# Two-layer sequence-mixing network with a dense and an expert feed-forward

A Trainium2 kernel in raw Bass, and a series of changes to it. Each change is traced through the code, then its result is given.

The kernel runs two layers: mixing branches of convolution and gating, a feed-forward (dense in layer 0, eight experts in layer 1) and a gated per-layer input. `sp` streams weight slots of 32 blocks through the six positions of `ring`; `pe` multiplies them into PSUM, with banks 0 to 3 rotating for the dense projections, while `dve` evacuates the banks, `act` applies the table functions and `pool` prepares constants and stores results. Semaphores order everything: `landed` and `slots_used` guard the ring, `acc_ready` and `acc_evac` guard the rotating banks, and further named semaphores guard the other buffers. The experts run as units of at most `CAP` gathered tokens, and a second set of units, loaded by its own loop in `sp`, runs when `flag` shows that an expert holds more than `CAP` tokens.

## The inputs

The reference program's inputs, by name, type and shape:

~~~text
x_prompt: float32 [1, 256, 1024]
x_sample: float32 [8, 1, 1024]
state_conv_a: float32 [2, 8, 2, 384]
state_conv_c: float32 [2, 8, 30, 384]
p_prompt: float32 [2, 1, 256, 256]
p_sample: float32 [2, 8, 1, 256]
g_mix: float32 [2, 1024]
w_in: float32 [2, 1024, 2432]
w_conv_a: float32 [2, 3, 384]
w_s: float32 [2, 4, 128, 128]
b_s: float32 [2, 4, 128]
g_ln_b: float32 [2, 256]
b_ln_b: float32 [2, 256]
w_conv_c: float32 [2, 31, 384]
b_conv_c: float32 [2, 384]
g_ln_c: float32 [2, 384]
b_ln_c: float32 [2, 384]
g_out: float32 [2, 1024]
w_o: float32 [2, 1024, 1024]
g_ffn: float32 [2, 1024]
w_ff_gate: float32 [1, 1024, 2816]
w_ff_up: float32 [1, 1024, 2816]
w_ff_down: float32 [1, 2816, 1024]
w_router: float32 [1, 1024, 8]
w_ex_gate: float32 [1, 8, 1024, 2048]
w_ex_up: float32 [1, 8, 1024, 2048]
w_ex_down: float32 [1, 8, 2048, 1024]
g_ple: float32 [2, 1024]
w_ple_gate: float32 [2, 1024, 1024]
w_ple_proj: float32 [2, 256, 1024]
g_final: float32 [1024]
~~~

## The kernel

This version passes the check below. Parts that the changes do not touch are left out, as marked.

~~~python
from contextlib import ExitStack
import concourse.bass as bass
from concourse import mybir
F32 = mybir.dt.float32
I32 = mybir.dt.int32
ALU = mybir.AluOpType
ACT = mybir.ActivationFunctionType
AX_X = mybir.AxisListType.X
P = 128
D_MODEL, SEQ, DEPTH, NB = 1024, 256, 2, 8
HEAD = 64
D_A, D_B = 3 * D_MODEL // 8, D_MODEL // 4
D_C = D_MODEL - D_A - D_B
TAPS_A, TAPS_C = 3, 31
D_PLE, D_FF, N_EXP, D_EXP = 256, 11 * D_MODEL // 4, 8, 2 * D_MODEL
EPS = 1e-6
T = SEQ + NB
KD = D_MODEL // P
CA, CB, CC = D_A // P, D_B // P, D_C // P
NHEAD = D_B // HEAD
CHUNKS = SEQ // P
KF, KE, KP = D_FF // P, D_EXP // P, D_PLE // P
TT = CHUNKS + 1
TOKS = [P] * CHUNKS + [NB]
CAP = 96
ROUNDS = -(-T // CAP)
UNITS = ROUNDS * N_EXP
WBLOCKS = 32
RING = 6
PRE_MOE = (2 * (KD * (3 * CA + 2 * CB + 2 * CC) + KP * KD + KD * KD) + 3 * KF * KD + KD * KD) // WBLOCKS
UNIT_SLOTS = 3 * KE * KD // WBLOCKS
GU_SLOTS = 2 * KE * KD // WBLOCKS
TAIL_SLOTS = KD * KD // WBLOCKS
SLOTS = PRE_MOE + N_EXP * UNIT_SLOTS + TAIL_SLOTS
assert UNIT_SLOTS % RING == 0
PAR = {}
_at = 0
for _name, _n in (("g_mix", KD), ("g_ln_b", CB), ("b_ln_b", CB), ("b_conv_c", CC), ("g_ln_c", CC),
                  ("b_ln_c", CC), ("g_out", KD), ("g_ffn", KD), ("g_ple", KD), ("g_final", KD),
                  ("w_conv_a", CA * TAPS_A), ("w_conv_c", CC * TAPS_C), ("b_s", CB * P), ("w00", CB),
                  ("w_sT", NHEAD * P), ("w_router", KD * N_EXP)):
    PAR[_name] = (_at, _n)
    _at += _n
NPAR = _at
NST_A, NST_C = CA * NB * (TAPS_A - 1), CC * NB * (TAPS_C - 1)
N_ZC, N_ZAB = 2 * CC, 3 * CA + 2 * CB
BASE = []
_at = 0
for _l in range(DEPTH):
    _b = {}
    for _name, _n in (("zc", N_ZC), ("zab", N_ZAB), ("pp", KD), ("wo", KD),
                      ("ff", 2 * KF if _l == 0 else 0), ("down", KD if _l == 0 else 0), ("ple", KD)):
        _b[_name] = _at
        _at += _n
    BASE.append(_b)
BANKS = 4
def build(nc, wstream, x_in, p_in, par_in, state_in, y_out, a_prompt, a_sample, c_prompt, c_sample, v_sample):
    with ExitStack() as ctx:
        def sb(name, shape, dt=F32):
            return ctx.enter_context(nc.sbuf_tensor(name, shape, dt))
        def sem(name):
            return ctx.enter_context(nc.semaphore(name))
        ring = sb("ring", [P, RING, WBLOCKS, P])
        h = sb("h", [P, KD, T])
        gh = sb("gh", [P, KD, T])
# ... lines 66 to 104 left out
        GT = rstd2
# ... lines 106 to 108 left out
        def cut(*shape):
            n = 1
            for k in shape:
                n *= k
            v = small[:, _s[0]:_s[0] + n]
            _s[0] += n
            return v if len(shape) == 1 else v.rearrange(
                "p (a b) -> p a b", b=shape[1]) if len(shape) == 2 else v.rearrange(
                "p (a b c) -> p a b c", b=shape[1], c=shape[2])
# ... lines 118 to 132 left out
        bank = [ctx.enter_context(nc.psum_tensor(f"bank{i}", [P, 512], F32)) for i in range(8)]
        def col(l, name, i=0):
            o = PAR[name][0] + i
            return par[:, l, o:o + 1]
        def cols(l, name):
            o, n = PAR[name]
            return par[:, l, o:o + n]
# ... lines 140 to 151 left out
        L = [{n: sem(f"{n}_{l}") for n in (
            "gh_mix", "sq_mix", "ms_mix", "root_mix", "sigmoid_zc", "glu", "gelu", "taps",
            "mean_b", "xc_b", "sq_b", "var_b", "root_b", "rs_b", "ln_b", "vt", "vtok", "mixed",
            "mean_c", "xc_c", "sq_c", "var_c", "root_c", "rs_c", "y_c", "y_a", "y_b", "ys_sq",
# ... lines 156 to 158 left out
        F = {n: sem(n) for n in ("ms_fin", "root_fin", "y_fin", "normed", "turned", "ntok", "logits",
                                 "exp_in", "exp_out", "member", "ranks")}
        M = [{n: sem(f"{n}_{k}") for n in (
            "onehot", "gated", "gathered", "xg", "gu_ready", "silu", "gu_free", "gt_turned", "gt", "down",
            "yT", "y_turned", "ytok", "sc_ready", "sc_free")} for k in ("moe", "over")]
        block = ctx.enter_context(nc.Block())
        @block.sync
        def _(sp):
            sp.dma_start(h[:, :, :], x_in).then_inc(x_loaded, 16)
            def layer_inputs(l):
                sp.dma_start(par[:, l, :], par_in[l]).then_inc(loaded[l], 16)
                sp.dma_start(sta[:, l], state_in[l, :, 0:NST_A].rearrange(
                    "p (c b k) -> p c b k", c=CA, b=NB)).then_inc(loaded[l], 16)
                sp.dma_start(stc[:, l], state_in[l, :, NST_A:NST_A + NST_C].rearrange(
                    "p (c b k) -> p c b k", c=CC, b=NB)).then_inc(loaded[l], 16)
                sp.dma_start(pe_in[:, l], p_in[l]).then_inc(loaded[l], 16)
            def load(slot, pos):
                sp.dma_start(ring[:, pos], wstream[slot].rearrange("p (w n) -> p w n", n=P)).then_inc(landed[pos], 16)
            layer_inputs(0)
            for s in range(RING):
                load(s, s)
            layer_inputs(1)
            turns = (PRE_MOE + N_EXP * UNIT_SLOTS) // RING
            with sp.Fori(1, turns) as n:
                for pos in range(RING):
                    sp.wait_ge(slots_used, n * RING + (pos + 1 - RING))
                    sp.dma_start(ring[:, pos], wstream[bass.ds(n * RING + pos, 1)].rearrange(
                        "s p (w n) -> p (s w) n", n=P)).then_inc(landed[pos], 16)
            for s in range(turns * RING, PRE_MOE + N_EXP * UNIT_SLOTS):
                sp.wait_ge(slots_used, s - RING + 1)
                load(s, s % RING)
            sp.wait_ge(flag_ready, 1)
            some = sp.value_load(flag[0:1, 0:1], min_val=0, max_val=1)
            with sp.If(some > 0):
                sp.wait_ge(slots_used, PRE_MOE + N_EXP * UNIT_SLOTS)
                with sp.Fori(0, ROUNDS - 1) as r:
                    with sp.Fori(0, N_EXP) as e:
                        for j in range(UNIT_SLOTS):
                            pos = (PRE_MOE + j) % RING
                            sp.wait_ge(over_used, r * (N_EXP * UNIT_SLOTS) + e * UNIT_SLOTS + (j + 1))
                            sp.dma_start(ring[:, pos], wstream[bass.ds(e * UNIT_SLOTS + (PRE_MOE + j), 1)].rearrange(
                                "s p (w n) -> p (s w) n", n=P)).then_inc(over_landed[pos], 16)
                sp.wait_ge(over_used, (ROUNDS - 1) * N_EXP * UNIT_SLOTS + RING)
            for s in range(SLOTS - TAIL_SLOTS, SLOTS):
                sp.wait_ge(slots_used, s - RING + 1)
                load(s, s % RING)
        @block.gpsimd
        def _(pool):
            for d, t in ones.items():
                pool.memset(t[:, :], 1.0 / d).then_inc(consts, 1)
            pool.memset(eps[:, :], EPS).then_inc(consts, 1)
            pool.memset(ident[:, :], 0.0).then_inc(consts, 1)
            pool.memset(before[:, :], 1.0).then_inc(consts, 1)
            pool.memset(lt8[:, :, :], 1.0).then_inc(consts, 1)
            pool.memset(apad[:, :, 0:TAPS_A - 1], 0.0).then_inc(consts, 1)
            pool.memset(cpad[:, :, 0:TAPS_C - 1], 0.0).then_inc(consts, 1)
            pool.iota(iota[:, :], [[1, CAP]], base=0, channel_multiplier=0,
                      allow_small_or_imprecise_dtypes=True).then_inc(consts, 1)
            n = len(ones) + 7
            pool.wait_ge(consts, n)
            pool.affine_select(out=ident[:, :], in_=ident[:, :], compare_op=ALU.not_equal, fill=1.0,
                               base=0, pattern=[[-1, P]], channel_multiplier=1).then_inc(consts, 1)
            pool.affine_select(out=before[:, :], in_=before[:, :], compare_op=ALU.is_gt, fill=0.0,
                               base=0, pattern=[[1, P]], channel_multiplier=-1).then_inc(consts, 1)
            pool.affine_select(out=lt8[:, :, :], in_=lt8[:, :, :], compare_op=ALU.is_gt, fill=0.0,
                               base=0, pattern=[[1, N_EXP], [-1, N_EXP]], channel_multiplier=0).then_inc(consts, 1)
            for l in range(DEPTH):
                pool.wait_ge(loaded[l], 64)
                v = cols(l, "w_sT").rearrange("p (h t) -> p h t", t=P)
                pool.affine_select(out=v, in_=v, compare_op=ALU.is_ge, fill=0.0, base=0,
                                   pattern=[[0, NHEAD], [1, P]], channel_multiplier=-1).then_inc(L[l]["w_sT"], 1)
            for l in range(DEPTH):
                S = L[l]
                pool.wait_ge(S["glu"], 2 * CC)
                pool.dma_start(c_prompt[l], cpad[:, :, SEQ:SEQ + TAPS_C - 1]).then_inc(stored, 16)
                pool.dma_start(c_sample[l], xc[:, :, :, :]).then_inc(stored, 16)
                pool.wait_ge(S["ln_b"], CB)
                pool.dma_start(v_sample[l], lnb[:, :, SEQ:T]).then_inc(stored, 16)
                pool.wait_ge(S["y_a"], 1)
                pool.dma_start(a_prompt[l], apad[:, :, SEQ:SEQ + TAPS_A - 1]).then_inc(stored, 16)
                pool.dma_start(a_sample[l], xa[:, :, :, :]).then_inc(stored, 16)
                pool.wait_ge(stored, 80 * (l + 1))
                pool.nop().then_inc(S["tails"], 1)
            for c in range(0, KD, 4):
                pool.wait_ge(F["y_fin"], c + 4)
                pool.dma_start(y_out[:, c:c + 4, :], yn[:, c:c + 4, :]).then_inc(stored, 16)
            pool.wait_ge(stored, 16 * (5 * DEPTH + 2))
        def route(pe):
            pe.wait_ge(F["normed"], KD)
            for j in range(TT):
                for half in range(2):
                    b = (2 * j + half) % BANKS
                    if 2 * j + half >= BANKS:
                        pe.wait_ge(F["ntok"], 2 * j + half - BANKS + 1)
                    for c in range(4):
                        k = half * 4 + c
                        mm = pe.transpose(bank[b][0:TOKS[j], c * P:(c + 1) * P], gh[:, k, j * P:j * P + TOKS[j]],
                                          ident[:, :])
                    mm.then_inc(F["turned"], 1)
            wr = cols(1, "w_router").rearrange("p (k e) -> p k e", e=N_EXP)
            for j in range(TT):
                for k in range(KD):
                    mm = pe.matmul(bank[5][0:TOKS[j], j * N_EXP:(j + 1) * N_EXP], gh[:, k, j * P:j * P + TOKS[j]],
                                   wr[:, k, :], start=(k == 0), stop=(k == KD - 1))
            mm.then_inc(F["logits"], 1)
            pe.wait_ge(F["member"], 1)
            for j in range(TT + 1):
                n = TOKS[j] if j < TT else P
                for i in range(min(j, TT - 1) + 1):
                    w = before if i == j else ones[1]
                    mm = pe.matmul(bank[6][0:n, j * N_EXP:(j + 1) * N_EXP], w[0:TOKS[i], 0:n],
                                   member[0:TOKS[i], i, 0:N_EXP], start=(i == 0), stop=(i == min(j, TT - 1)))
            mm.then_inc(F["ranks"], 1)
        def experts(pe, S, units, slot_landed, slot_used, turn, prior):
            def gather():
                for k in range(KD):
                    for j in range(TT):
                        mm = pe.matmul(bank[2 + k // 4][:, (k % 4) * CAP:(k % 4 + 1) * CAP],
                                       ntok[0:TOKS[j], j, k * P:(k + 1) * P], onehot[0:TOKS[j], j, :],
                                       start=(j == 0), stop=(j == TT - 1))
                    if k % 4 == 3:
                        mm.then_inc(S["gathered"], 1)
            def turn_back(u):
                pe.wait_ge(S["yT"], 2 * u + 2)
                for k in range(KD):
                    mm = pe.transpose(bank[2 + k // 4][0:CAP, (k % 4) * P:(k % 4 + 1) * P], yT[:, k, :], ident[:, :])
                    if k % 4 == 3:
                        mm.then_inc(S["y_turned"], 1)
            def add_back(u, ks, last=None):
                for k in ks:
                    if k == 0:
                        pe.wait_ge(S["gt"], u + 1)
                        pe.wait_ge(S["ytok"], 2 * u + 2)
                    pe.wait_ge(S["sc_free"], KD * u + (k + 1))
                    pe.matmul(bank[6 + k % 2][:, 0:T], ytok[:, k * P:(k + 1) * P], GT[0:CAP, :],
                              start=True, stop=True).then_inc(S["sc_ready"], 1)
            pe.wait_ge(S["onehot"], 1)
            gather()
            with pe.Fori(0, units) as u:
                for j in range(UNIT_SLOTS):
                    pos = (PRE_MOE + j) % RING
                    if j < GU_SLOTS:
                        if j == 0:
                            pe.wait_ge(S["xg"], 2 * u + 2)
                        pe.wait_ge(S["gu_free"], GU_SLOTS * u + (j + 1))
                    elif j == GU_SLOTS:
                        pe.wait_ge(S["gu_free"], GU_SLOTS * u + (GU_SLOTS + 2))
                    pe.wait_ge(slot_landed[pos], u * (16 * (UNIT_SLOTS // RING)) + 16 * turn(j))
                    for w in range(WBLOCKS):
                        if j < GU_SLOTS:
                            i, k = divmod(w, KD)
                            mm = pe.matmul(bank[j % 2][:, i * CAP:(i + 1) * CAP], ring[:, pos, w, :], xg[:, k, :],
                                           start=(k == 0), stop=(k == KD - 1))
                        else:
                            d, k = divmod((j - GU_SLOTS) * WBLOCKS + w, KE)
                            mm = pe.matmul(bank[4 + d // 4][:, (d % 4) * CAP:(d % 4 + 1) * CAP], ring[:, pos, w, :],
                                           hexp[:, k, :], start=(k == 0), stop=(k == KE - 1))
                            if k == KE - 1 and d % 4 == 3:
                                mm.then_inc(S["down"], 1)
                        if w == 0:
                            mm.then_inc(slot_used, 1)
                    if j < GU_SLOTS:
                        mm.then_inc(S["gu_ready"], 1)
                    if j == 1:
                        turn_back(u)
                    elif j == 2:
                        add_back(u, range(0, 4))
                    elif j == 3:
                        add_back(u, range(4, 8))
                    elif j == 6:
                        pe.wait_ge(S["sc_free"], KD * u + (KD + 1))
                        for i in range(TT):
                            mm = pe.transpose(bank[6][0:CAP, i * P:i * P + TOKS[i]], gated[0:TOKS[i], i, :],
                                              ident[0:TOKS[i], 0:TOKS[i]])
                        mm.then_inc(S["gt_turned"], 1)
                    elif j == GU_SLOTS - 1:
                        pe.wait_ge(S["onehot"], u + 2)
                        gather()
            turn_back(units)
            add_back(units, range(KD))
        @block.tensor
        def _(pe):
            used = [0]
            def dense_blocks(n_blocks_done, n):
                for b in range(n_blocks_done, n_blocks_done + n):
                    s, w = divmod(b, WBLOCKS)
                    if w == 0:
                        pe.wait_ge(landed[s % RING], 16 * (s // RING + 1))
                    yield ring[:, s % RING, w, :], w == 0 and 0 < s < SLOTS - TAIL_SLOTS
            def project(first_chunk, n_chunks, rhs, k_waits=None):
                for i in range(n_chunks):
                    c = first_chunk + i
                    if c >= BANKS:
                        pe.wait_ge(acc_evac, c - BANKS + 1)
                    for k, (w, tell) in enumerate(dense_blocks(used[0], len(rhs))):
                        if i == 0 and k_waits:
                            pe.wait_ge(*k_waits[k])
                        mm = pe.matmul(bank[c % BANKS][:, 0:T], w, rhs[k], start=(k == 0), stop=(k == len(rhs) - 1))
                        if tell:
                            mm.then_inc(slots_used, 1)
                    mm.then_inc(acc_ready, 1)
                    used[0] += len(rhs)
            def average(out, d, srcs, signal, waits=None):
                for k, s in enumerate(srcs):
                    if waits:
                        pe.wait_ge(waits[0], waits[1] + k)
                    mm = pe.matmul(out[:, 0:T], ones[d][:, :], s, start=(k == 0), stop=(k == len(srcs) - 1))
                mm.then_inc(signal, 1)
            ghs = [gh[:, k, :] for k in range(KD)]
            ghs_mix = [gh_mix[:, k, :] for k in range(KD)]
            pe.wait_ge(consts, len(ones) + 10)
            for l in range(DEPTH):
                S, B = L[l], BASE[l]
                average(bank[4], D_MODEL, [sq[:, k, :] for k in range(KD)], S["ms_mix"], (S["sq_mix"], 1))
                project(B["zc"], N_ZC, ghs_mix, [(S["gh_mix"], k + 1) for k in range(KD)])
                project(B["zab"], 2 * CB, ghs_mix)
                average(bank[5], D_B, [zb[:, c, :] for c in range(CB)], S["mean_b"], (S["gelu"], 1))
                project(B["zab"] + 2 * CB, 2, ghs_mix)
                pe.wait_ge(S["sq_b"], 1)
                average(bank[5], D_B, [sq[:, c, :] for c in range(CB)], S["var_b"])
                project(B["zab"] + 2 * CB + 2, 3 * CA - 2, ghs_mix)
                pe.wait_ge(S["ln_b"], CB)
                for t in range(CHUNKS):
                    for c in range(CB):
                        mm = pe.transpose(bank[5][:, (t * CB + c) * P:(t * CB + c + 1) * P],
                                          lnb[:, c, t * P:(t + 1) * P], ident[:, :])
                mm.then_inc(S["vt"], 1)
                average_c = [cv[:, c, :] for c in range(CC)]
                pe.wait_ge(S["taps"], 1)
                average(bank[4], D_C, average_c, S["mean_c"])
                pe.wait_ge(loaded[l], 64)
                project(B["pp"], 4, [pe_in[:, l, k, :] for k in range(KP)])
                pe.wait_ge(S["vtok"], 1)
                pe.wait_ge(S["w_sT"], 1)
                wsT = cols(l, "w_sT").rearrange("p (h t) -> p h t", t=P)
                for t in range(CHUNKS):
                    for c in range(CB):
                        for j in range(2):
                            mm = pe.matmul(bank[6 + t][:, (c * 2 + j) * P:(c * 2 + j + 1) * P],
                                           vtok[:, t, c * P:(c + 1) * P], wsT[:, 2 * c + j, :], start=True, stop=True)
                mm.then_inc(S["mixed"], 1)
                pe.wait_ge(S["sq_c"], 1)
                average(bank[5], D_C, [sq[:, CB + c, :] for c in range(CC)], S["var_c"])
                project(B["pp"] + 4, KD - 4, [pe_in[:, l, k, :] for k in range(KP)])
                at = 0
                for g, (d, n) in enumerate(((D_A, CA), (D_B, CB), (D_C, CC))):
                    pe.wait_ge(S["ys_sq"], g + 1)
                    average(bank[4 + g], d, [sq[:, at + c, :] for c in range(n)], S["y_ms"])
                    at += n
                project(B["wo"], KD, [yn[:, k, :] for k in range(KD)], [(S["yn"], k + 1) for k in range(KD)])
                average(bank[4], D_MODEL, [sq[:, k, :] for k in range(KD)], S["ms_ffn"], (S["sq_ffn"], 1))
                if l == 0:
                    project(B["ff"], 2 * KF, ghs, [(S["gh_ffn"], k + 1) for k in range(KD)])
                    project(B["down"], KD, [hid[:, k, :] for k in range(KF)], [(S["hid"], k + 1) for k in range(KF)])
                else:
                    route(pe)
                    experts(pe, M[0], N_EXP, landed, slots_used, lambda j: (PRE_MOE + j) // RING + 1, 1)
                    pe.wait_ge(flag_ready, 1)
                    some = pe.value_load(flag[0:1, 0:1], min_val=0, max_val=1)
                    with pe.If(some > 0):
                        experts(pe, M[1], UNITS - N_EXP, over_landed, over_used, lambda j: j // RING + 1, 0)
                    used[0] += N_EXP * UNIT_SLOTS * WBLOCKS
                average(bank[4], D_MODEL, [sq[:, k, :] for k in range(KD)], S["ms_ple"], (S["sq_ple"], 1))
                project(B["ple"], KD, ghs, [(S["gh_ple"], k + 1) for k in range(KD)])
            average(bank[4], D_MODEL, [sq[:, k, :] for k in range(KD)], F["ms_fin"], (L[1]["y_fin_sq"], 1))
        def gu_halves(j):
            return bank[j % 2][:, 0:4 * CAP].rearrange("p (f g t) -> p g f t", g=2, t=CAP)
        sg = sig[:, :, 0:2 * CAP].rearrange("p b (f t) -> p b f t", t=CAP)
        def expert_gates(act, S, units):
            with act.Fori(0, units) as u:
                for j in range(GU_SLOTS):
                    act.wait_ge(S["gu_ready"], GU_SLOTS * u + (j + 1))
                    act.wait_ge(S["gu_free"], GU_SLOTS * u + (j + 1))
                    nc.scalar.activation(sg[:, j % 2], gu_halves(j)[:, 0], ACT.Silu).then_inc(S["silu"], 1)
        @block.scalar
        def _(act):
            def root_of(src, dst, ready, signal):
                act.wait_ge(*ready)
                nc.scalar.activation(dst[:, :], src[:, 0:T], ACT.Sqrt, bias=eps[:, :]).then_inc(signal, 1)
# ... lines 438 to 441 left out
            for l in range(DEPTH):
                S, B = L[l], BASE[l]
                root_of(bank[4], root, (S["ms_mix"], 1), S["root_mix"])
                for c in range(CC):
                    act.wait_ge(acc_evac, B["zc"] + 2 * c + 2)
                    nc.scalar.activation(sig[:, c % 2, :], pp[:, 2 * c + 1, :], ACT.Sigmoid).then_inc(S["sigmoid_zc"], 1)
                    if c == 0:
# ... lines 449 to 451 left out
                for c in range(CB):
                    act.wait_ge(acc_evac, B["zab"] + c + 1)
                    nc.scalar.activation(zb[:, c, :], ycat[:, c, :], ACT.Gelu_apprx_tanh).then_inc(S["gelu"], 1)
                for c in range(CB, 2 * CB):
                    act.wait_ge(acc_evac, B["zab"] + c + 1)
                    nc.scalar.activation(zb[:, c, :], ycat[:, c, :], ACT.Gelu_apprx_tanh).then_inc(S["gelu"], 1)
                act.wait_ge(S["xc_b"], 1)
# ... lines 459 to 476 left out
                for g in range(3):
                    if g:
                        act.wait_ge(S["yn"], (0, CA, CA + CB)[g])
                    root_of(bank[4 + g], root, (S["y_ms"], g + 1), S["y_root"])
                for k in range(KD):
# ... lines 482 to 516 left out
        def route_tokens(dve, link, S):
# ... lines 518 to 570 left out
            link(v.tensor_reduce(most[0:1, :], bank[6][0:1, TT * N_EXP:(TT + 1) * N_EXP], AX_X, ALU.max))
            v.tensor_scalar(flag[0:1, 0:1], most[0:1, :], float(CAP), None, ALU.is_gt).then_inc(flag_ready, 1)
            dve.wait_ge(flag_ready, 1)
        def expert_rows(dve, S, units, first_unit):
            v = nc.vector
            def one_hot(u, what, out):
                for j in range(TT):
                    n = TOKS[j]
                    i = v.tensor_scalar(out[0:n, j, :], iota[0:n, :], place[0:n, j, bass.ds(u, 1)],
                                        what[0:n, j, bass.ds(u, 1)], ALU.is_equal, ALU.mult)
                return i
            def sums(u, ks):
                for k in ks:
                    dve.wait_ge(S["sc_ready"], KD * u + (k + 1))
                    v.tensor_tensor(h[:, k, :], h[:, k, :], bank[6 + k % 2][:, 0:T], ALU.add).then_inc(S["sc_free"], 1)
            def rows_out(u):
                for half in range(2):
                    dve.wait_ge(S["y_turned"], 2 * u + (half + 1))
                    v.tensor_copy(ytok[:, half * 512:(half + 1) * 512], bank[2 + half][0:CAP, :]).then_inc(S["ytok"], 1)
            def rows_in(u):
                for half in range(2):
                    dve.wait_ge(S["gathered"], 2 * u + (half + 1))
                    v.tensor_copy(xg[:, half * 4:half * 4 + 4, :].rearrange("p c t -> p (c t)"),
                                  bank[2 + half][:, 0:4 * CAP]).then_inc(S["xg"], 1)
            for half in range(2):
                v.memset(yT[:, half * 4:half * 4 + 4, :], 0.0).then_inc(S["yT"], 1)
            v.memset(GT[0:CAP, :], 0.0).then_inc(S["gt"], 1)
            one_hot(first_unit, member, onehot).then_inc(S["onehot"], 1)
            dve.wait_ge(S["gt"], 1)
            for i in range(2):
                dve.nop().then_inc(S["gu_free"], 1)
                dve.nop().then_inc(S["sc_free"], 1)
            if first_unit:
                for i in range(RING):
                    dve.nop().then_inc(over_used, 1)
            rows_in(0)
            with dve.Fori(0, units) as u:
                one_hot(u + (first_unit + 1), member, onehot).then_inc(S["onehot"], 1)
                one_hot(u + first_unit, weight, gated).then_inc(S["gated"], 1)
                for j in range(GU_SLOTS):
                    dve.wait_ge(S["silu"], GU_SLOTS * u + (j + 1))
                    v.tensor_tensor(hexp[:, 2 * j:2 * j + 2, :], sg[:, j % 2], gu_halves(j)[:, 1], ALU.mult).then_inc(
                        S["gu_free"], 1)
                    if j == 1:
                        rows_out(u)
                    elif j == 2:
                        sums(u, range(0, 4))
                    elif j == 3:
                        sums(u, range(4, 8))
                    elif j == 6:
                        dve.wait_ge(S["gt_turned"], u + 1)
                        v.tensor_copy(GT[0:CAP, :], bank[6][0:CAP, 0:T]).then_inc(S["gt"], 1)
                rows_in(u + 1)
                for half in range(2):
                    dve.wait_ge(S["down"], 2 * u + (half + 1))
                    v.tensor_copy(yT[:, half * 4:half * 4 + 4, :].rearrange("p c t -> p (c t)"),
                                  bank[4 + half][:, 0:4 * CAP]).then_inc(S["yT"], 1)
            rows_out(units)
            sums(units, range(KD))
        @block.vector
        def _(dve):
            steps = [0]
            def link(ins):
                steps[0] += 1
                ins.then_inc(dve_step, 1)
                dve.wait_ge(dve_step, steps[0])
            def tick(ins):
                steps[0] += 1
                ins.then_inc(dve_step, 1)
                return steps[0]
            def gain(l, name, k, signal, dst=gh):
                nc.vector.tensor_scalar(dst[:, k, :], h[:, k, :], col(l, name, k), None, ALU.mult).then_inc(signal, 1)
            def reciprocal_root(ready, dst=rstd):
                dve.wait_ge(*ready)
                link(nc.vector.reciprocal(dst[:, :], root[:, :]))
            def evacuate(chunk, dst, scale=rstd):
                dve.wait_ge(acc_ready, chunk + 1)
                nc.vector.tensor_tensor(dst, bank[chunk % BANKS][:, 0:T], scale[:, :], ALU.mult).then_inc(acc_evac, 1)
            def add_to_h(chunk, k):
                dve.wait_ge(acc_ready, chunk + 1)
                nc.vector.tensor_tensor(h[:, k, :], h[:, k, :], bank[chunk % BANKS][:, 0:T], ALU.add).then_inc(acc_evac, 1)
                dve.wait_ge(acc_evac, chunk + 1)
            dve.wait_ge(consts, len(ones) + 10)
            dve.wait_ge(x_loaded, 16)
            dve.wait_ge(loaded[0], 64)
            for k in range(KD):
                gain(0, "g_mix", k, L[0]["gh_mix"], gh_mix)
            for l in range(DEPTH):
                S, B = L[l], BASE[l]
                dve.wait_ge(loaded[l], 64)
                if l:
                    dve.wait_ge(L[l - 1]["tails"], 1)
                nc.vector.tensor_copy(xa[:, :, :, 0:TAPS_A - 1], sta[:, l])
                link(nc.vector.tensor_copy(xc[:, :, :, 0:TAPS_C - 1], stc[:, l]))
                reciprocal_root((S["root_mix"], 1))
                wc = cols(l, "w_conv_c").rearrange("p (c k) -> p c k", k=TAPS_C)
                for c in range(CC):
                    evacuate(B["zc"] + 2 * c, pp[:, 2 * c, :])
                    evacuate(B["zc"] + 2 * c + 1, pp[:, 2 * c + 1, :])
                    dve.wait_ge(S["sigmoid_zc"], c + 1)
                    dve.wait_ge(acc_evac, B["zc"] + 2 * c + 1)
                    nc.vector.tensor_tensor(cpad[:, c, TAPS_C - 1:], pp[:, 2 * c, 0:SEQ], sig[:, c % 2, 0:SEQ],
                                            ALU.mult).then_inc(S["glu"], 1)
# ... lines 674 to 699 left out
                def some_taps(n):
                    for _ in range(n):
                        next(taps, None)
# ... lines 703 to 725 left out
                for c in range(CA):
# ... lines 727 to 734 left out
                    link(nc.vector.tensor_reduce(up[:, 0, SEQ:T], pv, AX_X, ALU.add))
                    dve.wait_ge(acc_evac, at + 2 * CA + c + 1)
                    i = nc.vector.tensor_tensor(ycat[:, c, :], ycat[:, c, :], up[:, 0, :], ALU.mult)
                    if c == CA - 1:
# ... lines 739 to 760 left out
                for t in range(CHUNKS):
                    for j in range(2):
                        rows = slice(HEAD * j, HEAD * (j + 1))
                        src = bank[6 + t][rows, :].rearrange("p (c j t) -> p j c t", j=2, t=P)[:, j]
                        nc.vector.tensor_tensor(ycat[rows, CA:CA + CB, t * P:(t + 1) * P], src, bs[rows], ALU.add)
                for c in range(CB):
                    i = nc.vector.tensor_scalar(ycat[:, CA + c, SEQ:T], lnb[:, c, SEQ:T], col(l, "w00", c),
                                                bs[:, c, 0:1], ALU.mult, ALU.add)
                link(i)
                dve.wait_ge(S["gelu"], 2 * CB)
                nc.vector.tensor_tensor(ycat[:, CA:CA + CB, :], ycat[:, CA:CA + CB, :], zb[:, CB:2 * CB, :],
                                        ALU.mult).then_inc(S["y_b"], 1)
                for k in range(4, KD):
# ... lines 774 to 777 left out
                at = 0
                for g, n in enumerate((CA, CB, CC)):
                    reciprocal_root((S["y_root"], g + 1))
                    for c in range(at, at + n):
# ... lines 782 to 784 left out
                for k in range(KD):
                    add_to_h(B["wo"] + k, k)
                    gain(l, "g_ffn", k, S["gh_ffn"])
                reciprocal_root((S["root_ffn"], 1))
                if l == 0:
# ... lines 790 to 796 left out
                        nc.vector.tensor_tensor(hid[:, f, :], hid[:, f, :], sig[:, f % 2, :], ALU.mult).then_inc(
                            S["hid"], 1)
                    for k in range(KD):
                        add_to_h(B["down"] + k, k)
                        gain(l, "g_ple", k, S["gh_ple"])
                else:
                    route_tokens(dve, link, S)
                    expert_rows(dve, M[0], N_EXP, 0)
                    dve.wait_ge(flag_ready, 1)
                    some = dve.value_load(flag[0:1, 0:1], min_val=0, max_val=1)
                    with dve.If(some > 0):
                        expert_rows(dve, M[1], UNITS - N_EXP, N_EXP)
                    dve.wait_ge(M[0]["sc_free"], KD * (N_EXP + 1) + 2)
                    for k in range(KD):
                        gain(l, "g_ple", k, S["gh_ple"])
                reciprocal_root((S["root_ple"], 1))
                for k in range(KD):
                    if k >= 2:
                        dve.wait_ge(S["sig_ple"], k - 1)
                    evacuate(B["ple"] + k, up[:, k % 2, :])
                    dve.wait_ge(S["sig_ple"], k + 1)
                    link(nc.vector.tensor_tensor(pp[:, k, :], pp[:, k, :], sig[:, k % 2, :], ALU.mult))
                    if l + 1 < DEPTH:
                        link(nc.vector.tensor_tensor(h[:, k, :], h[:, k, :], pp[:, k, :], ALU.add))
                        gain(l + 1, "g_mix", k, L[l + 1]["gh_mix"], gh_mix)
                    else:
                        nc.vector.tensor_tensor(h[:, k, :], h[:, k, :], pp[:, k, :], ALU.add).then_inc(S["y_fin_h"], 1)
            reciprocal_root((F["root_fin"], 1))
            dve.wait_ge(L[DEPTH - 1]["y_fin_h"], KD)
            for k in range(KD):
                nc.vector.scalar_tensor_tensor(yn[:, k, :], h[:, k, :], col(0, "g_final", k), rstd[:, :], ALU.mult,
                                               ALU.mult).then_inc(F["y_fin"], 1)
def _blocks(w, order=None):
    import numpy as np
    k, n = w.shape
    b = w.reshape(k // P, P, n // P, P).transpose(2, 0, 1, 3)
    if order is not None:
        b = b[np.asarray(order)]
    return b.reshape(-1, P, P)
def _features(a):
    import numpy as np
    lead = a.shape[:-1]
    b = a.reshape(*lead, a.shape[-1] // P, P)
    return np.moveaxis(np.moveaxis(b, -1, 0), -1, 1)
def kernel(**inputs):
# ... lines 842 to 844 left out
    a = {k: np.asarray(v) for k, v in inputs.items()}
    ca = list(range(CA))
    o_gc, o_xa, o_b, o_c = CA, 2 * CA, 3 * CA, 3 * CA + 2 * CB
    in_order = [o_c + CC * j + c for c in range(CC) for j in range(2)]
    in_order += [o_b + CB + c for c in range(CB)] + [o_b + c for c in range(CB)]
    in_order += [o for c in ca for o in (o_gc + c, o_xa + c)] + ca
    def gate_up(g, u):
        b = np.stack([_blocks(g).reshape(-1, KD, P, P), _blocks(u).reshape(-1, KD, P, P)], axis=1)
        return b.reshape(-1, P, P)
# ... lines 854 to 866 left out
    def tokens(prompt, sample):
        return _features(np.concatenate([prompt.reshape(SEQ, -1), sample.reshape(NB, -1)]))
# ... lines 869 to 894 left out
    aps = [nc.dram_tensor(n, v.shape, F32, kind="ExternalInput").ap() for n, v in arrays.items()]
    aps += [nc.dram_tensor(n, s, F32, kind="ExternalOutput").ap() for n, s in outs.items()]
    build(nc, *aps)
    r = _run(nc, [arrays], core_ids=[0]).results[0]
    def rows(v, lead):
        v = np.moveaxis(np.moveaxis(v, 1, -1), 0, -1)
        return np.ascontiguousarray(v.reshape(*lead, -1))
# ... lines 902 to 908 left out
~~~

## The check

Each version is built for the chip and then run in the instruction-level simulator with its race detector on. The run must end, and the outputs must be finite and agree with the reference within bounds. A version can fail by a data race (a PSUM bank conflict among them), a semaphore race, a deadlock, NaN or inf, wrong values, a read of memory that it has not written, or a refusal by the build. The simulator fills memory that was never written with NaN and refuses most reads of bytes that still belong to an earlier tile.

## Change 1, to the kernel above

This one passes the check and is taken as given; a later change starts from it.

~~~diff
--- before.py
+++ after.py
@@ -195,10 +195,10 @@
                     with sp.Fori(0, N_EXP) as e:
                         for j in range(UNIT_SLOTS):
                             pos = (PRE_MOE + j) % RING
-                            sp.wait_ge(over_used, r * (N_EXP * UNIT_SLOTS) + e * UNIT_SLOTS + (j + 1))
+                            sp.wait_ge(over_used, r * (N_EXP * UNIT_SLOTS) + e * UNIT_SLOTS + (j + 2))
                             sp.dma_start(ring[:, pos], wstream[bass.ds(e * UNIT_SLOTS + (PRE_MOE + j), 1)].rearrange(
                                 "s p (w n) -> p (s w) n", n=P)).then_inc(over_landed[pos], 16)
-                sp.wait_ge(over_used, (ROUNDS - 1) * N_EXP * UNIT_SLOTS + RING)
+                sp.wait_ge(over_used, (ROUNDS - 1) * N_EXP * UNIT_SLOTS + RING + 1)
             for s in range(SLOTS - TAIL_SLOTS, SLOTS):
                 sp.wait_ge(slots_used, s - RING + 1)
                 load(s, s % RING)
~~~

## Change 2, to the kernel above

~~~diff
--- before.py
+++ after.py
@@ -627,6 +627,7 @@
                                   bank[4 + half][:, 0:4 * CAP]).then_inc(S["yT"], 1)
             rows_out(units)
             sums(units, range(KD))
+            dve.wait_ge(S["sc_free"], KD * (units + 1) + 2)
         @block.vector
         def _(dve):
             steps = [0]
@@ -806,7 +807,6 @@
                     some = dve.value_load(flag[0:1, 0:1], min_val=0, max_val=1)
                     with dve.If(some > 0):
                         expert_rows(dve, M[1], UNITS - N_EXP, N_EXP)
-                    dve.wait_ge(M[0]["sc_free"], KD * (N_EXP + 1) + 2)
                     for k in range(KD):
                         gain(l, "g_ple", k, S["gh_ple"])
                 reciprocal_root((S["root_ple"], 1))
~~~

The wait on `M[0]["sc_free"]` after the overflow branch is removed, and `expert_rows` now ends with a wait on its own `S["sc_free"]`. Two things are to be checked: whether `S["sc_free"]` reaches `KD * (units + 1) + 2` in every call, and whether each `gain` with `"g_ple"` reads `h` only after the last `sums` write, with or without overflow.

`expert_rows` raises `S["sc_free"]` by two `dve.nop()` increments and by one for each write in `sums`. The loop issues eight writes per unit, and `sums(units, range(KD))` issues eight more. For `M[0]`, with 8 units, that is 2 + 72 = 74, and the wait is 8 * 9 + 2 = 74. For `M[1]`, with 16 units, it is 2 + 136 = 138 against 8 * 17 + 2 = 138. All increments come from instructions that `dve` issues ahead of the wait, so the wait adds no new way to block.

Each of the `sums` increments stands on the `tensor_tensor` that writes `h[:, k, :]` and fires when it completes. Without overflow the `M[0]` wait precedes the `gain` calls that follow the branch; with overflow the `M[1]` wait does as well.

Overflow itself does not occur here. In that branch `sp` waits for `slots_used` of 129, while `dense_blocks` gives 32 and `experts` 96, so 128. The kernel above has that wait and is stated to pass, so `flag` is 0, and the first call's wait for 74 orders `h`.

Verdict: it passes the check.

Result: the version passed the check.

## Change 3, on top of change 1

~~~diff
--- before.py
+++ after.py
@@ -22,7 +22,7 @@
 KF, KE, KP = D_FF // P, D_EXP // P, D_PLE // P
 TT = CHUNKS + 1
 TOKS = [P] * CHUNKS + [NB]
-CAP = 96
+CAP = 72
 ROUNDS = -(-T // CAP)
 UNITS = ROUNDS * N_EXP
 WBLOCKS = 32
@@ -269,7 +269,7 @@
                     mm = pe.matmul(bank[6][0:n, j * N_EXP:(j + 1) * N_EXP], w[0:TOKS[i], 0:n],
                                    member[0:TOKS[i], i, 0:N_EXP], start=(i == 0), stop=(i == min(j, TT - 1)))
             mm.then_inc(F["ranks"], 1)
-        def experts(pe, S, units, slot_landed, slot_used, turn, prior):
+        def experts(pe, S, units, slot_landed, slot_used, turn):
             def gather():
                 for k in range(KD):
                     for j in range(TT):
@@ -278,10 +278,12 @@
                                        start=(j == 0), stop=(j == TT - 1))
                     if k % 4 == 3:
                         mm.then_inc(S["gathered"], 1)
-            def turn_back(u):
+            def turn_back(u, tell=False):
                 pe.wait_ge(S["yT"], 2 * u + 2)
                 for k in range(KD):
                     mm = pe.transpose(bank[2 + k // 4][0:CAP, (k % 4) * P:(k % 4 + 1) * P], yT[:, k, :], ident[:, :])
+                    if k == 0 and tell:
+                        mm.then_inc(slot_used, 1)
                     if k % 4 == 3:
                         mm.then_inc(S["y_turned"], 1)
             def add_back(u, ks, last=None):
@@ -334,7 +336,7 @@
                     elif j == GU_SLOTS - 1:
                         pe.wait_ge(S["onehot"], u + 2)
                         gather()
-            turn_back(units)
+            turn_back(units, tell=True)
             add_back(units, range(KD))
         @block.tensor
         def _(pe):
@@ -412,11 +414,11 @@
                     project(B["down"], KD, [hid[:, k, :] for k in range(KF)], [(S["hid"], k + 1) for k in range(KF)])
                 else:
                     route(pe)
-                    experts(pe, M[0], N_EXP, landed, slots_used, lambda j: (PRE_MOE + j) // RING + 1, 1)
+                    experts(pe, M[0], N_EXP, landed, slots_used, lambda j: (PRE_MOE + j) // RING + 1)
                     pe.wait_ge(flag_ready, 1)
                     some = pe.value_load(flag[0:1, 0:1], min_val=0, max_val=1)
                     with pe.If(some > 0):
-                        experts(pe, M[1], UNITS - N_EXP, over_landed, over_used, lambda j: j // RING + 1, 0)
+                        experts(pe, M[1], UNITS - N_EXP, over_landed, over_used, lambda j: j // RING + 1)
                     used[0] += N_EXP * UNIT_SLOTS * WBLOCKS
                 average(bank[4], D_MODEL, [sq[:, k, :] for k in range(KD)], S["ms_ple"], (S["sq_ple"], 1))
                 project(B["ple"], KD, ghs, [(S["gh_ple"], k + 1) for k in range(KD)])
@@ -627,6 +629,7 @@
                                   bank[4 + half][:, 0:4 * CAP]).then_inc(S["yT"], 1)
             rows_out(units)
             sums(units, range(KD))
+            dve.wait_ge(S["sc_free"], KD * (units + 1) + 2)
         @block.vector
         def _(dve):
             steps = [0]
@@ -806,7 +809,6 @@
                     some = dve.value_load(flag[0:1, 0:1], min_val=0, max_val=1)
                     with dve.If(some > 0):
                         expert_rows(dve, M[1], UNITS - N_EXP, N_EXP)
-                    dve.wait_ge(M[0]["sc_free"], KD * (N_EXP + 1) + 2)
                     for k in range(KD):
                         gain(l, "g_ple", k, S["gh_ple"])
                 reciprocal_root((S["root_ple"], 1))
~~~

`CAP` drops to 72, the final `turn_back` adds one increment of `slot_used`, the unused `prior` goes, and the `sc_free` wait moves into `expert_rows`. Two things are to be checked: whether `slots_used` and `over_used` reach exactly the counts `sp` needs without releasing a `ring` position early, and whether every buffer, bank slice and loop bound derived from `CAP` stays consistent at 72.

`dense_blocks` raises `slots_used` for slots 1 to 32, `experts` raises it 96 times, and the last `turn_back` adds one: 129, the count `sp` needs before overflow loads. That transpose follows every matmul of slot 128, and by the Trainium skill's TensorE page matmuls complete in program order, so the ring is free. The remaining waits end at 125, so the extra count releases nothing early. With `ROUNDS` at 4 the second call has 24 units: `over_used` ends at 6 + 288 + 1 = 295, and the closing wait is 3 * 96 + 7 = 295. Overflow load g waits for g + 2, so load 6 follows slot 1's first matmul, when slot 0 is read out.

At 72, `4 * CAP` is 288 of a bank's 512 columns and `2 * CAP` is 144 of 264 in `sig`. Four rounds hold 288 tokens, above 264, and the last `one_hot` index, 23 + 8 + 1, equals `UNITS`. The moved wait asks for 74 and 202; the increments are 2 + 8 * 9 and 2 + 8 * 25. Both values of `flag` run to the end with `h` settled before `gain`.

Verdict: it passes the check.

Result: the version passed the check.

## Change 4, to the kernel above

~~~diff
--- before.py
+++ after.py
@@ -818,7 +818,7 @@
                     link(nc.vector.tensor_tensor(pp[:, k, :], pp[:, k, :], sig[:, k % 2, :], ALU.mult))
                     if l + 1 < DEPTH:
                         link(nc.vector.tensor_tensor(h[:, k, :], h[:, k, :], pp[:, k, :], ALU.add))
-                        gain(l + 1, "g_mix", k, L[l + 1]["gh_mix"], gh_mix)
+                        gain(l + 1, "g_mix", k, L[l + 1]["gh_mix"])
                     else:
                         nc.vector.tensor_tensor(h[:, k, :], h[:, k, :], pp[:, k, :], ALU.add).then_inc(S["y_fin_h"], 1)
             reciprocal_root((F["root_fin"], 1))
~~~

The `gain` call that prepares the next layer now writes `gh` instead of `gh_mix`, inside the loop over the `B["ple"]` chunks. Two things are to be checked: whether the `B["ple"]` matmuls have finished reading `gh[:, k, :]` when it is rewritten, and whether the buffer read through `ghs_mix` in layer 1 holds that layer's scaled `h`.

`project(B["ple"], KD, ghs, ...)` runs chunks 87 to 94 in layer 0, and each chunk reads all eight slices of `gh`, beginning with `gh[:, 0, :]`. For k = 0 `dve` waits in `evacuate` for `acc_ready` of 88, which tells only that chunk 87 and those before it are complete. `pe` may be ahead or behind: chunk 89, into `bank[1]`, needs `acc_evac` of 86, and the `add_to_h(B["down"] + k, k)` loop already left 87. The `sig_ple` wait and the `link` calls concern the gate of chunk 87 and the update of `h`. So when `gain` for k = 0 writes `gh[:, 0, :]`, nothing orders it after the reads of that slice by chunk 89 or its neighbours. The write can replace the operand of matmuls still to come, which would corrupt their sums on a chip too.

There is a second fault. `L[l + 1]["gh_mix"]` still counts to 8, but layer 1's scaled `h` is not placed in `gh_mix`, so its `zc` chunks would multiply other values. Those begin at chunk 95, while the conflict on `gh` arises at k = 0 of the `ple` loop and is met first.

Verdict: it fails with a data race.

Result: the version failed with a data race.

~~~text
RaceCondition: Single-core race (core 0)
WRITE(gh) without proper synchronization with prior op READ(gh) which is PE instruction #831, but this WRITE is only synchronized with PE instructions through #822.
Prior Instruction I-1380 :  PE Matmult wait:S[acc_evacuated]>=86 out=[dt.float32@bank1_set:[[512, 128], [1, 264]]] in=[dt.float32@gh_set:[[2112, 128], [1, 264]], dt.float32@ring_set+1024:[[24576, 128], [1, 128]]] start_tensor_calc=True stop_tensor_calc=False tile_size=(128, 128) tile_position=(0, 0) 
[cut]
~~~
